# A change to a kernel

A Trainium2 kernel in raw Bass. Each change is traced through the code before it is run; then its result is given, and at the end why.

## The inputs

From the reference program:

~~~python
D_MODEL = 2048
BATCH = 1
SEQ = 256
DEPTH = 1
GRID_W = 64
CTX_LEN = 256
F32 = jnp.float32
N_BRANCH = 4
RMS_EPS = 1e-6
CONV_DIM = 512
CONV_WIDTH = 31
LN_EPS = 1e-5
SSD_HEADS = 12
SSD_HEAD_DIM = 64
SSD_DIM = SSD_HEADS * SSD_HEAD_DIM
SSD_GROUPS = 4
SSD_STATE = 128
SSD_CONV = 5
SSD_CHUNK = 128
SSD_XBC = SSD_DIM + 2 * SSD_GROUPS * SSD_STATE
SSD_IN = SSD_DIM + SSD_XBC + 2 * SSD_HEADS
FOURIER_GROUPS = 4
FOURIER_GROUP_DIM = 128
FOURIER_DIM = FOURIER_GROUPS * FOURIER_GROUP_DIM
RWKV_HEADS = 8
RWKV_HEAD_DIM = 64
RWKV_DIM = RWKV_HEADS * RWKV_HEAD_DIM
DECAY_LORA = 64
ICL_LORA = 64
GATE_LORA = 128
GN_EPS = 64e-5
RWKV_IN = 3 * RWKV_DIM + 2 * DECAY_LORA + ICL_LORA + GATE_LORA
RWKV_OFFSETS = [RWKV_DIM, 2 * RWKV_DIM, 3 * RWKV_DIM, 3 * RWKV_DIM + DECAY_LORA, 3 * RWKV_DIM + 2 * DECAY_LORA, 3 * RWKV_DIM + 2 * DECAY_LORA + ICL_LORA]
REC_IN = SSD_IN + RWKV_IN
IN_DIM = REC_IN + 2 * CONV_DIM + FOURIER_DIM + N_BRANCH * D_MODEL
D_FF = 4 * D_MODEL
def setup_inputs(seed=0):
    out = dict(first_inputs(seed))
    for name, value in second_inputs(seed + 1).items():
        if name != "x":
            out[name + "_2"] = value
    return out
def setup_inputs(seed=0):
    import zlib
    import numpy as np
    out = dict(_drawn_inputs(seed))
    spreads = {}
    factors = {'rwkv_k_k': 3.94,
     'b_ada_2': 8.0,
     'g_mix_2': 7.969,
     'b_f_2': 3.07,
     'pool_scale_2': 8.0,
     'lru_conv_b_2': 200.0,
     'lru_wa_2': 6.148,
     'lru_ba_2': 200.0,
     'lru_bi_2': 200.0,
     'lru_lambda_2': 2.819,
     'g_ffn_2': 7.356,
     'ffn_conv_b_2': 53.02}
    for name, (base, spread) in spreads.items():
        noise = np.random.default_rng([zlib.crc32(name.encode()), seed]).standard_normal(out[name].shape)
        drawn = base * np.exp(spread * noise) if base else spread * noise
        out[name] = __import__('jax').numpy.asarray(drawn.astype(out[name].dtype))
    for name, factor in factors.items():
        out[name] = (out[name] * factor).astype(out[name].dtype)
    return out
~~~

## The kernel

This version passes the check below. Parts that the changes do not touch are left out, as marked.

~~~python
from contextlib import ExitStack
import numpy as np
import concourse.bass as bass
from concourse import mybir
ALU = mybir.AluOpType
ACT = mybir.ActivationFunctionType
AX = mybir.AxisListType
F32 = mybir.dt.float32
F32R = mybir.dt.float32r
P = 128
D = 2048
T = 256
KT = D // P
TT = T // P
GRID_W = 64
ROWS = T // GRID_W
CONV, CONV_TAPS = 512, 31
SSD_H, SSD_P, SSD_G, SSD_N, SSD_TAPS = 12, 64, 4, 128, 5
SSD_DIM = SSD_H * SSD_P
SSD_XBC = SSD_DIM + 2 * SSD_G * SSD_N
SSD_IN = SSD_DIM + SSD_XBC + 2 * SSD_H
RW_H, RW_N, RW_DIM = 8, 64, 512
# ... lines 23 to 38 left out
CT = CONV // P
ST = SSD_DIM // P
FT = FFT // P
RT = RW_DIM // P
XT_TILES = SSD_XBC // P
SLOTS = 4
G_SLOTS = 2
UNIT = KT * P
PARTS2 = (16, 16, 12)
BO_K = CT + ST + FT + RT
def offsets(sizes):
    out, at = {}, 0
# ... lines 51 to 72 left out
SMALLS, SMALL_N = offsets([("w_aldt", KT * 88), ("w2", RW_DIM), ("a2", RW_DIM), ("g2", RW_DIM)])
SMALLS2, SMALL2_N = offsets([("wf", KT * AH), ("pool_w", 4 * P), ("lru_wa", 4 * P), ("lru_wi", 4 * P)])
def shape_constants():
# ... lines 76 to 92 left out
    for s in LEVELS:
        pair = (i // (2 * s) == t // (2 * s)) & (i // s != t // s)
# ... lines 95 to 109 left out
class Own:
    def __init__(self, eng, sem):
        self.eng, self.sem, self.n = eng, sem, 0
    def step(self, ins):
        ins.then_inc(self.sem, 1)
        self.n += 1
    def settle(self, back=0):
        if self.n > back:
            self.eng.wait_ge(self.sem, self.n - back)
class Banks:
    def __init__(self, full, free):
        self.full, self.free, self.used = full, free, [0] * len(full)
    def take(self, bank, n=1):
        first = self.used[bank]
        self.used[bank] += n
        return bank, first
def branch_kernel(nc, x_t, ctx_t, vecs, consts, smalls, smalls2, c_rows, mod_u, mod_r, ada_r, conv_u, ssd_u, rw_u, gate_u, bo_u, wo_u,
                  mlp_u, in2_u, out2_u, ffn_u, down2_u, out_t):
    ctx = ExitStack()
    with ctx:
        def sb(name, shape):
            return ctx.enter_context(nc.sbuf_tensor(name, shape, F32))
        def sem(name):
            return ctx.enter_context(nc.semaphore(name))
        def sb_and_parts(name, shape):
            with nc.sbuf_tensor(name, shape, F32) as plain:
                pass
# ... lines 137 to 143 stand in the diff
        rows_buf, c_row = rows4[:, 0:G_SLOTS, :], rows4[:, G_SLOTS:, :]
        g_acc = sb("g_acc", [P, G_SLOTS])
        csT = sb("csT", [P, KT, 2])
        modT = sb("modT", [P, 32, 2])
        modx = sb("modx", [P, 64])
        adaT = sb("adaT", [P, 96])
        coef = sb("coef", [P, 6 * KT])
        WORK = (nc.sbuf_bytes_remaining // 4) // 8 * 8 - 8
        work, work_parts = sb_and_parts("work", [P, WORK])
        ps = ctx.enter_context(nc.psum_tensor("ps", [P, 8, 512], F32))
# ... lines 154 to 156 left out
        def vec(name, a=0, b=None):
            o, n = VECS[name]
            return V[:, o + a:o + (n if b is None else b)]
        def eps(i):
            return kc("eps", i, i + 1)
        def w(at, n, **kw):
            v = work[:, at:at + n]
            assert at + n <= WORK, (at, n, WORK)
            if kw:
                names = list(kw)
                v = v.rearrange("p (" + " ".join(names) + " z) -> p " + " ".join(names) + " z", **kw)
            return v
# ... lines 169 to 173 left out
        W0 = BO_K * T
        w_ready = [sem(f"w_ready{s}") for s in range(SLOTS)]
        w_used = sem("w_used")
        bk = Banks([sem(f"bank_full{b}") for b in range(8)], [sem(f"bank_free{b}") for b in range(8)])
        pe_done = sem("pe_done")
        dve_done = sem("dve_done")
        act_done = sem("act_done")
        pool_done = sem("pool_done")
        vecs_in, x_in, consts_in, smalls_in = sem("vecs_in"), sem("x_in"), sem("consts_in"), sem("smalls_in")
        def full(eng, use):
            eng.wait_ge(bk.full[use[0]], use[1] + 1)
        def emptied(use, ins):
            ins.then_inc(bk.free[use[0]], 1)
        def evacuated(eng, use):
            eng.wait_ge(bk.free[use[0]], use[1] + 1)
        def acquire(pe, use, it=None, k=0):
            if it is not None:
                pe.wait_ge(bk.free[use[0]], it * k + use[1])
            elif use[1] > 0:
                pe.wait_ge(bk.free[use[0]], use[1])
        def unit_done(eng, u, it=0, k=0):
            eng.wait_ge(w_used, u + 1 + (it * k if k else 0))
        units = [0]
# ... lines 197 to 200 left out
        def slot(n):
            return ring[:, n % SLOTS, :]
        def fetch(sp, src, at, n, size=UNIT):
            def one(j, it, wait):
                u = at + j
                if wait:
                    sp.wait_ge(w_used, u - SLOTS + 1 + (4 * it if it is not None else 0))
                i = j if it is None else j + 4 * it
                sp.dma_start(slot(u)[:, 0:size], src[i][:, 0:size]).then_inc(w_ready[u % SLOTS], 16)
            first = 0
            if at < SLOTS:
                for j in range(SLOTS):
                    one(j, None, False)
                first = SLOTS
            if n - first >= 8:
                rounds = (n - first) // 4
# ... lines 217 to 222 left out
        def unit_ready(pe, u, it=0):
# ... lines 224 to 232 left out
        row_free, col_done = sem("row_free"), sem("col_done")
        c_row_in, c_row_sig, c_row_silu = (sem(n) for n in ("c_row_in", "c_row_sig", "c_row_silu"))
        ADA0 = 64
# ... lines 236 to 255 left out
        def column(dve, dst, bias, row, tile, k, it=None, step=0):
            j = tile % G_SLOTS
            off = it * step if it is not None else 0
            dve.wait_ge(rows_ready[j], off * 16 // G_SLOTS + 16 * (tile // G_SLOTS + 1) if it is None else
                        it * (16 * step // G_SLOTS) + 16 * (tile // G_SLOTS + 1))
            dve.wait_ge(col_done, off + tile + 1)
            dve.tensor_tensor_reduce(rows_buf[:, j, :], rows_buf[:, j, :], c_row[:, row, :], 1.0, 0.0, ALU.mult, ALU.add,
                                     g_acc[:, j:j + 1]).then_inc(row_free, 1)
            dve.wait_ge(row_free, off + tile + G_SLOTS + 1)
            dve.tensor_tensor(dst[:, bass.ds(off + k, 1)], g_acc[:, j:j + 1], bias[:, bass.ds(off + k, 1)], ALU.add).then_inc(col_done, 1)
# ... lines 266 to 273 left out
            def scalar(act, own):
                act.dma_start(V[:, :], vecs).then_inc(vecs_in, 16)
                act.dma_start(xT[:, :, :], x_t).then_inc(x_in, 16)
                act.dma_start(ctxT, ctx_t).then_inc(x_in, 16)
                act.dma_start(K[:, :], consts).then_inc(consts_in, 16)
                act.wait_ge(vecs_in, 16)
                act.activation(csT[:, :, :].rearrange("p k c -> p (k c)"), vec("c"), ACT.Sigmoid).then_inc(c_sig, 1)
            def vector(dve, own):
                dve.sem_inc(row_free, G_SLOTS)
                dve.sem_inc(col_done, G_SLOTS)
                dve.wait_ge(c_sig, 1)
                flat = csT[:, :, :].rearrange("p k c -> p (k c)")
                dve.tensor_tensor(flat, flat, vec("c"), ALU.mult).then_inc(c_silu, 1)
            def tensor(pe, own):
                pe.wait_ge(c_silu, 1)
                mod_pair(pe, None)
                with pe.Fori(1, 4) as it:
                    mod_pair(pe, it)
# ... lines 292 to 356 left out
        def gemm_pair(pe, u, rhs, outs, uses, it=None, k=0, step=0):
            for o in range(2):
                unit_ready(pe, u + o, it * (step // SLOTS) if it is not None else 0)
                if o < len(uses):
                    acquire(pe, uses[o], it, k)
                for kt in range(KT):
                    mm = pe.matmul(outs[o], wtile(u + o, kt), rhs(kt), start=kt == 0, stop=kt == KT - 1)
                mm.then_inc(w_used, 1)
        def main_rhs(kt):
# ... lines 366 to 368 left out
        def pair(b):
            return [ps[:, b, 0:T], ps[:, b, T:]]
# ... lines 371 to 387 left out
        conv_ready = sem("conv_ready")
        use_f1 = [bk.take(3 + g) for g in range(FT)]
        use_f2 = [bk.take(3 + g) for g in range(2)]
# ... lines 391 to 429 left out
            def scalar(act, own):
                for n in range(6):
                    unit_done(act, seg_cf + 2 * n + 1)
                    i = n % 2 * 2
                    dst, f = ((sgT, ACT.Sigmoid), (valT, ACT.Copy), (ufT, ACT.Copy))[n // 2]
                    emptied(cf_use[n], act.activation(flat(dst[:, i:i + 2, :]), ps[:, n % 2, :], f))
                for g in range(FT):
                    full(act, use_f1[g])
                    emptied(use_f1[g], act.activation(z1[:, g, :, :].rearrange("p l n -> p (l n)"), ps[:, 3 + g, :], ACT.Copy))
                for h in range(2):
                    full(act, use_f2[h])
                    emptied(use_f2[h], act.activation(flat(fftT[:, 2 * h:2 * h + 2, :]), ps[:, 3 + h, :], ACT.Copy))
# ... lines 442 to 698 left out
        xdd_ready, st_ready, m_ready, y_ready, yz_ready, ysq, ssd_ready = (sem(n) for n in (
# ... lines 700 to 702 left out
        class SsdScan:
# ... lines 704 to 778 left out
            def vector(dve, own):
# ... lines 780 to 784 left out
                for n in range(3):
# ... lines 786 to 793 left out
                    for d in range(2):
                        a = ORDER[d][n][0]
                        first = (0, 1)[d]
# ... lines 797 to 868 left out
        R0 = W0
# ... lines 870 to 872 left out
        G0 = R0 + 4608
# ... lines 874 to 886 left out
        y_tok = xflat[:, 3 * RT * T:].rearrange("p (a n) -> p a n", a=TT)
# ... lines 888 to 914 left out
        class RwIn:
# ... lines 916 to 1001 left out
            def vector(dve, own):
# ... lines 1003 to 1047 left out
                for j in range(RT):
                    rt = (rt_r, t1_r)[j % 2]
# ... lines 1050 to 1064 left out
        def d_mem(d):
# ... lines 1066 to 1069 left out
            free = WORK - SMALL_N + SMALLS["a2"][0]
# ... lines 1071 to 1075 left out
        ROUNDS = [(j, half) for j in range(RT) for half in (1, 0)]
# ... lines 1077 to 1079 left out
        rounds = []
        next_z = [aux() for _ in range(2)]
        for r, (j, half) in enumerate(ROUNDS):
# ... lines 1083 to 1126 left out
        class RwScan:
            def tensor(pe, own):
                pe.wait_ge(lora_ready, 1)
                def decays(r):
                    j, half = ROUNDS[r]
# ... lines 1132 to 1439 left out
            def gpsimd(pool, own):
                pool.wait_ge(consts_in, 16)
                for r, (j, half) in enumerate(ROUNDS):
                    u = rounds[r]
                    if r:
                        for d in range(2):
                            evacuated(pool, rounds[r - 1]["s"][-1][d])
# ... lines 1447 to 1452 left out
                        pool.tensor_tensor(Tt, Tt, ident_da(), ALU.add).then_inc(rsem["t_init"][h], 1)
                    for n, s in enumerate(LEVELS[2:]):
                        for h in range(2):
# ... lines 1456 to 1464 stand in the diff
                pe.wait_ge(gn_y, 1)
                for n in range(2 * TT):
                    a, q = n // 2, n % 2
                    use = use_gt[n]
                    acquire(pe, use)
# ... lines 1470 to 1476 stand in the diff
                            evacuated(dve, u["y"][h])
                y3 = y_tok.rearrange("p a (h n) -> p (a h) n", n=RW_N)
                sq3 = gsq.rearrange("p a (h n) -> p (a h) n", n=RW_N)
                s, m, v, rt = (gn[:, i].rearrange("p a h -> p (a h)") for i in range(4))
                own.step(dve.tensor_reduce(s, y3, AX.X, ALU.add))
                own.settle()
                own.step(dve.tensor_scalar(m, s, 1.0 / RW_N, None, ALU.mult))
                own.settle()
                own.step(dve.tensor_tensor(y3, y3, heads_bc(m, RW_N), ALU.subtract))
                own.settle()
# ... lines 1487 to 1506 stand in the diff
                    emptied(use_gt[n], act.activation(yT[:, 2 * q:2 * q + 2, blk4(a)],
                                                      ps[:, use_gt[n][0], 0:2 * P].rearrange("p (i t) -> p i t", i=2), ACT.Copy))
                for n in range(2 * TT):
                    evacuated(act, use_gt[n])
                for j in range(RT):
                    act.activation(yT[:, j, :], yT[:, j, :], ACT.Identity, bias=vec("rln_b", j, j + 1), scale=vec("rln_g", j, j + 1))\
# ... lines 1513 to 1605 stand in the diff
        nsq, nrs, nadd, hsc, hrd = (sem(n) for n in ("norm_squares", "norm_root", "x_added", "h2_scaled", "h2_ready"))
        norms, squares_done = [0], [0]
        NPAIR = KT // 2
        class Rms:
            def __init__(self, src, ready, squares=None, step=2):
                self.src, self.ready = src, ready
                self.squares = hT[:, :, 0:T] if squares is None else squares
                norms[0] += 1
                self.k = norms[0]
                self.step, self.first = step, squares_done[0]
                squares_done[0] += KT // step
                self.use = aux()
            def tensor(self, pe):
                acquire(pe, self.use)
                for kt in range(KT):
                    if kt % self.step == 0:
                        pe.wait_ge(nsq, self.first + kt // self.step + 1)
                    mm = pe.matmul(ps[:, self.use[0], 0:T], kc("ones"), self.squares[:, kt, :], start=kt == 0, stop=kt == KT - 1)
                mm.then_inc(bk.full[self.use[0]], 1)
            def scalar(self, act, squared=False):
                if not squared:
                    for n in range(NPAIR):
                        self.ready(act, n)
                        both = slice(2 * n, 2 * n + 2)
                        act.activation(self.squares[:, both, :], self.src[:, both, :], ACT.Square).then_inc(nsq, 1)
                full(act, self.use)
                emptied(self.use, act.activation(rtn, ps[:, self.use[0], 0:T], ACT.Sqrt, bias=eps(EPS_RMS), scale=1.0 / D))
            def vector(self, dve):
                evacuated(dve, self.use)
                dve.reciprocal(rtn, rtn).then_inc(nrs, 1)
                dve.wait_ge(nrs, self.k)
        def add_scaled(dve, own, src, col):
            for kt in range(KT + 1):
                if kt < KT:
                    own.step(dve.tensor_tensor(src[:, kt, :], src[:, kt, :], rtn, ALU.mult))
                if kt:
                    own.settle(1 if kt < KT else 0)
                    t = kt - 1
                    dve.scalar_tensor_tensor(xT[:, t, :], src[:, t, :], col[:, t:t + 1], xT[:, t, :], ALU.mult, ALU.add).then_inc(nadd, 1)
        def scale_split(dve, k, col, shift):
            lag = 2
            for n in range(KT + lag):
                if n < KT:
                    dve.scalar_tensor_tensor(hT[:, n, 0:T], xT[:, n, :], col[:, n:n + 1], rtn, ALU.mult, ALU.mult).then_inc(hsc, 1)
                if n >= lag:
                    t = n - lag
                    dve.wait_ge(hrd, k * KT + t + 1)
                    dve.scalar_tensor_tensor(h_low[:, t, :], hT[:, t, 0:T], shift[:, t:t + 1], h_high[:, t, :].bitcast(F32), ALU.add, ALU.subtract)\
                        .then_inc(x_split, 1)
        def shift_round(act, k, shift):
# ... lines 1656 to 1670 stand in the diff
                own.step(dve.tensor_copy(high[:, n:n + 4, :], x[:, n:n + 4, :]))
                own.settle()
                dve.tensor_tensor(low[:, n:n + 4, :], x[:, n:n + 4, :], high[:, n:n + 4, :].bitcast(F32), ALU.subtract).then_inc(x_split, 4)
        def unit_products(pe, u, use, x, off=0, it=None, k=0, kts=KT, split=None, ready=None):
            both, top, low_half = x
            b = use[0]
            pe.wait_ge(w_split, off + (u - SPLIT0 + 1))
            acquire(pe, use, it, k)
            for kt in range(kts):
# ... lines 1680 to 1683 left out
                columns = slice(kt * P, (kt + 1) * P)
                high, low = w_high[:, u % SLOTS, columns], ring_parts[:, u % SLOTS, columns]
                if kt == 0:
                    pe.matmul(ps[:, b, :], high, both(kt), start=True, stop=False)
# ... lines 1688 to 1691 left out
            mm.then_inc(w_used, 1)
        FIRST, SECOND = slice(0, T), slice(T, 2 * T)
        h_low, h_high = hT_parts[:, :, 0:T], hT_parts[:, :, T:]
# ... lines 1695 to 1702 left out
        def small_out(act, u, b, dst, half, half_out, off=0):
            unit_done(act, u, off, 1)
            act.activation(dst, ps[:, b:b + 1, half], ACT.Copy).then_inc(half_out, 1)
        def large_add(dve, n, b, dst, half, half_out):
            dve.wait_ge(half_out, n)
            dve.tensor_tensor(dst, dst, ps[:, b:b + 1, half], ALU.add).then_inc(bk.free[b], 1)
        def width_done(eng, use):
            for b in range(2):
                eng.wait_ge(bk.free[b], use[b][1] + KT // 2)
        seg_wo = segment(KT)
        use_wo = [bk.take(b, KT // 2) for b in range(2)]
        yT1 = w(W0, KT * T, a=KT)
        sq1 = w(W0 + KT * T, KT * T, a=KT)
        rms_y1 = Rms(yT1, None, sq1, 1)
        rms_x1 = Rms(xT[:, :, :], lambda e, n: e.wait_ge(nadd, 2 * n + 2))
        smallw2 = w(WORK - T - SMALL2_N, SMALL2_N)
        smalls2_in, wo_half = sem("smalls2_in"), sem("wo_half")
# ... lines 1720 to 1726 stand in the diff
                rms_y1.tensor(pe)
                rms_x1.tensor(pe)
            def scalar(act, own):
                act.wait_ge(col_done, G_SLOTS + ADA0 + 96)
                for n in range(AHEAD_ACT):
                    round_unit(act, seg_wo + n)
                with act.Fori(0, KT // 4) as it:
                    for j in range(4):
                        small_out(act, seg_wo + j, j % 2, yT1[:, bass.ds(it * 4 + j, 1), :], SECOND, wo_half, it * 4)
                        act.wait_ge(bk.free[j % 2], it * 2 + (use_wo[j % 2][1] + j // 2 + 1))
                        act.activation(sq1[:, bass.ds(it * 4 + j, 1), :], yT1[:, bass.ds(it * 4 + j, 1), :], ACT.Square).then_inc(nsq, 1)
                        round_unit(act, seg_wo + j + AHEAD_ACT, it * 4)
                rms_y1.scalar(act, squared=True)
# ... lines 1740 to 1749 stand in the diff
                        large_add(dve, it * 4 + (j + 1), j % 2, yT1[:, bass.ds(it * 4 + j, 1), :], FIRST, wo_half)
                rms_y1.vector(dve)
                dve.wait_ge(x_in, 48)
                add_scaled(dve, own, yT1, gn1)
                rms_x1.vector(dve)
                scale_split(dve, 0, gsc2, modx[:, KT:2 * KT])
        QUARTERS = KF // KT
        seg_mlp = segment(QUARTERS * 2 * KT)
        use_mlp = [bk.take(b, QUARTERS * KT) for b in range(2)]
        act_parts = work_parts[:, 0:2 * KT * T].rearrange("p (a t) -> p a t", a=KT)
# ... lines 1760 to 1762 left out
        up_half, sqr_done, act_split, act_hi, y2_part = (sem(n) for n in ("up_half", "sqr_done", "act_split", "act_hi", "y2_part"))
        rms_y2 = Rms(yT2, lambda e, n: [e.wait_ge(bk.free[b], use_mlp[b][1] + QUARTERS * KT - KT // 2 + n + 1) for b in range(2)])
        def add_down(dve, n, b, y, part):
            dve.tensor_tensor(y, y, ps[:, b:b + 1, FIRST], ALU.add).then_inc(part, 1)
            dve.wait_ge(part, n)
            dve.tensor_tensor(y, y, ps[:, b:b + 1, SECOND], ALU.add).then_inc(bk.free[b], 1)
        class Mlp:
            def sync(sp):
                fetch(sp, mlp_u, seg_mlp, QUARTERS * 2 * KT)
            def tensor(pe, own):
                with pe.Fori(0, QUARTERS) as q:
                    for n in range(2 * KT):
                        def hidden_ready(kt):
                            if n == KT and kt in (0, KT - 2, KT - 1):
                                pe.wait_ge(act_split, q * KT + (2 + (KT - 2 if kt == 0 else kt + 1)))
                        x = low_then_high(hT_parts) if n < KT else low_then_high(act_parts)
                        unit_products(pe, seg_mlp + n, (n % 2, use_mlp[n % 2][1] + n // 2), x, q * (2 * KT), q, KT,
                                      split=KT if n == 0 else None, ready=hidden_ready)
                rms_y2.tensor(pe)
            def scalar(act, own):
                act.wait_ge(nadd, KT)
                with act.Fori(0, QUARTERS) as q:
                    for n in range(2 * KT):
                        if n < KT:
                            act.wait_ge(act_split, q * KT + (n + 1))
                            small_out(act, seg_mlp + n, n % 2, rl[:, n % 2:n % 2 + 1, :], FIRST, up_half, q * (2 * KT))
                            act.wait_ge(sqr_done, q * KT + (n + 1))
                            act.activation(act_high[:, n:n + 1, :], rl[:, n % 2:n % 2 + 1, :], ACT.Copy).then_inc(act_hi, 1)
                        round_unit(act, seg_mlp + n + AHEAD_ACT, q * (2 * KT))
                rms_y2.scalar(act)
            def vector(dve, own):
# ... lines 1794 to 1796 left out
                dve.sem_inc(act_split, 2)
                with dve.Fori(0, QUARTERS) as q:
                    for n in range(2 * KT):
# ... lines 1800 to 1802 left out
                        if n < KT:
                            r = rl[:, b:b + 1, :]
                            large_add(dve, q * KT + (n + 1), b, r, SECOND, up_half)
                            dve.wait_ge(bk.free[b], q * KT + (use_mlp[b][1] + n // 2 + 1))
                            dve.scalar_tensor_tensor(r, r, 0.0, r, ALU.max, ALU.mult).then_inc(sqr_done, 1)
                            dve.wait_ge(act_hi, q * KT + (n + 1))
                            dve.tensor_tensor(act_low[:, n:n + 1, :], r, act_high[:, n:n + 1, :].bitcast(F32), ALU.subtract).then_inc(act_split, 1)
# ... lines 1810 to 1819 left out
        in2_half = sem("in2_half")
# ... lines 1821 to 1823 left out
        rms_x2 = Rms(xT[:, :, :], lambda e, n: e.wait_ge(nadd, KT + 2 * n + 2))
# ... lines 1825 to 1844 left out
            def scalar(act, own):
                rms_x2.scalar(act)
                shift_round(act, 1, adaT[:, 0:KT])
                with act.Fori(0, 9) as it:
                    for j in range(4):
                        small_out(act, seg_in2 + j, j % 2, u2[:, bass.ds(it * 4 + j, 1), :], FIRST, in2_half, it * 4)
                        round_unit(act, seg_in2 + j + AHEAD_ACT, it * 4)
            def vector(dve, own):
                own.step(dve.scalar_tensor_tensor(gmix, adaT[:, KT:2 * KT], 1.0, vec("g_mix"), ALU.add, ALU.mult))
                own.step(dve.scalar_tensor_tensor(gffn, adaT[:, 4 * KT:5 * KT], 1.0, vec("g_ffn"), ALU.add, ALU.mult))
                own.settle()
                rms_x2.vector(dve)
                scale_split(dve, 1, gmix, adaT[:, 0:KT])
                with dve.Fori(0, 9) as it:
                    for j in range(4):
                        rest_unit(dve, seg_in2 + j + AHEAD_DVE, it * 4)
                        large_add(dve, it * 4 + (j + 1), j % 2, u2[:, bass.ds(it * 4 + j, 1), :], SECOND, in2_half)
# ... lines 1862 to 2130 left out
        y3 = w(0, KT * T, a=KT)
        rms_x3 = Rms(xT[:, :, :], lambda e, n: e.wait_ge(nadd, 2 * KT + 2 * n + 2))
# ... lines 2133 to 2147 left out
        out2_half, gate_half, upr_half, gpad_zero, gconv, gsilu, gmul, ghi, gact, gtap, y4_part, out_done = (sem(n) for n in (
            "out2_half", "gate_half", "upr_half", "gpad_zero", "gconv", "gsilu", "gmul", "ghi", "gact", "gtap", "y4_part", "out_done"))
        rms_x4 = Rms(xT[:, :, :], lambda e, n: e.wait_ge(nadd, 3 * KT + 2 * n + 2))
        taps2 = vec("ffn_cw").rearrange("p (a k) -> p a k", k=FFN_TAPS)
        class Ffn2:
            def sync(sp):
                fetch(sp, out2_u, seg_out2, KT)
                first = 0
                for n, tiles in enumerate(PARTS2):
                    fetch(sp, ffn_u[2 * first:2 * (first + tiles)], seg_ffn[n], 2 * tiles)
                    fetch(sp, down2_u[KT * n:KT * (n + 1)], seg_dn[n], KT, size=tiles * P)
                    first += tiles
                for n in range(0, KT, 4):
                    sp.wait_ge(out_done, n + 4)
                    sp.dma_start(out_t[:, n:n + 4, :], y3[:, n:n + 4, :]).then_inc(x_in, 16)
                sp.wait_ge(x_in, 48 + KT // 4 * 16)
            def tensor(pe, own):
                to_width(pe, seg_out2, use_out2, high_then_low(hT_parts), 3 * KT)
                rms_x3.tensor(pe)
                done = 2
                for n, tiles in enumerate(PARTS2):
                    with pe.Fori(0, tiles // 2) as it:
# ... lines 2170 to 2176 left out
                    with pe.Fori(0, KT // 4) as it:
                        for j in range(4):
                            unit_products(pe, seg_dn[n] + j, (j % 2, use_dn[n][j % 2][1] + j // 2), low_then_high(act_parts), it * 4, it, 2, kts=tiles,
                                          ready=hidden_ready if j == 0 else None)
                rms_x4.tensor(pe)
            def scalar(act, own):
# ... lines 2183 to 2189 left out
                first = 0
                for n, tiles in enumerate(PARTS2):
                    def hidden(it, begin=False, end=False):
                        for r in range(2):
# ... lines 2194 to 2198 left out
                            if not (begin and r == 0):
                                act.wait_ge(gmul, at)
                                act.activation(act_high[:, bass.ds(it * 2 + (r - 1), 1), :], gcv[:, 1 - r:2 - r, :], ACT.Copy).then_inc(ghi, 1)
# ... lines 2202 to 2209 left out
                    act.wait_ge(gmul, first + tiles)
                    act.activation(act_high[:, tiles - 1:tiles, :], gcv[:, 1:2, :], ACT.Copy).then_inc(ghi, 1)
# ... lines 2212 to 2219 left out
            def vector(dve, own):
# ... lines 2221 to 2231 left out
                for kt in range(KT):
                    dve.scalar_tensor_tensor(xT[:, kt, :], y3[:, kt, :], adaT[:, 2 * KT + kt:2 * KT + kt + 1], xT[:, kt, :], ALU.mult, ALU.add).then_inc(nadd, 1)
                own.step(dve.memset(gpad.rearrange("p r t -> p (r t)"), 0.0))
                own.settle()
                dve.sem_inc(gpad_zero, 1)
# ... lines 2237 to 2239 left out
                dve.sem_inc(gact, 2)
                dve.wait_ge(nadd, 3 * KT)
                own.settle()
                first = 0
                for n, tiles in enumerate(PARTS2):
# ... lines 2245 to 2252 left out
                    def hidden(it, begin=False, end=False):
                        for r in range(2):
# ... lines 2255 to 2260 left out
                            dve.wait_ge(bk.free[0], it * 2 + (use_ffn[n][0][1] + r + 1))
# ... lines 2262 to 2283 left out
                    if n:
                        for b in range(2):
                            dve.wait_ge(bk.free[b], use_dn[n - 1][b][1] + KT // 2)
# ... lines 2287 to 2297 left out
                for kt in range(KT):
                    dve.scalar_tensor_tensor(xT[:, kt, :], y4[:, kt, :], adaT[:, 5 * KT + kt:5 * KT + kt + 1], xT[:, kt, :], ALU.mult, ALU.add).then_inc(nadd, 1)
                rms_x4.vector(dve)
                for kt in range(KT):
                    dve.scalar_tensor_tensor(y3[:, kt, :], xT[:, kt, :], vec("final_g", kt, kt + 1), rtn, ALU.mult, ALU.mult).then_inc(out_done, 1)
        with nc.Block() as block:
# ... lines 2304 to 2315 left out
            def _(pe):
                own = Own(pe, pe_done)
                Mod.tensor(pe, own)
                Norm0.tensor(pe, own)
                ConvFft.tensor(pe, own)
                SsdIn.tensor(pe, own)
# ... lines 2322 to 2328 stand in the diff
                In2.tensor(pe, own)
                Mix2.tensor(pe, own)
                Ffn2.tensor(pe, own)
            @block.scalar
            def _(act):
# ... lines 2334 to 2336 left out
                ConvFft.scalar(act, own)
                ConvFft.scalar_norm(act, own)
                SsdIn.scalar(act, own)
# ... lines 2340 to 2346 stand in the diff
                In2.scalar(act, own)
                Mix2.scalar(act, own)
                Ffn2.scalar(act, own)
            @block.vector
            def _(dve):
# ... lines 2352 to 2354 left out
                ConvFft.vector(dve, own)
                ConvFft.vector_norm(dve, own)
                SsdIn.vector(dve, own)
# ... lines 2358 to 2364 stand in the diff
                In2.vector(dve, own)
                Mix2.vector(dve, own)
                Ffn2.vector(dve, own)
# ... lines 2368 to 2386 left out
def lay_out(i):
# ... lines 2388 to 2429 left out
        at, n = SMALLS[name]
# ... lines 2431 to 2436 left out
    gates = w_in[:, gt:].reshape(D, 4, KT // 2, 2 * P).transpose(0, 2, 1, 3).reshape(D, -1)
# ... lines 2438 to 2441 left out
    first = 0
# ... lines 2443 to 2445 left out
    return dict(
        x_t=tokens_last(i["x"]), ctx_t=tokens_last(i["ctx"]), vecs=vecs, consts=shape_constants(), smalls=smalls, smalls2=smalls2,
# ... lines 2448 to 2452 left out
        gate_u=by_units(gates), bo_u=by_units(bo, 2 * P), wo_u=by_units(i["w_o"][0]), mlp_u=mlp,
# ... lines 2454 to 2466 left out
~~~

## The check

Each version is built for the chip and then run in the instruction-level simulator with its race detector on. The run must end, and the outputs must be finite and agree with the reference within bounds. A version can fail by a data race, a semaphore race, a deadlock, NaN or inf, wrong values, a read of memory that it has not written, or a refusal by the build. The simulator fills memory that was never written with NaN and refuses most reads of bytes that still belong to an earlier tile.

## Change 1, to the kernel above

~~~diff
--- before.py
+++ after.py
@@ -137,7 +137,7 @@
             return plain, ctx.enter_context(nc.sbuf_tensor(name + "_parts", shape, F32R))
         ring, ring_parts = sb_and_parts("ring", [P, SLOTS, UNIT])
         hT, hT_parts = sb_and_parts("hT", [P, KT, 2 * T])
-        xT = sb("xT", [P, KT, T])
+        xT, xT_parts = sb_and_parts("xT", [P, KT, T])
         K = sb("K", [P, CONST_N])
         V = sb("V", [P, VEC_N])
         rows4, w_high = sb_and_parts("rows4", [P, SLOTS, UNIT])
@@ -1456,9 +1456,10 @@
                             full(pool, u["lev"][n][0][h])
                             pool.tensor_tensor(da(BIG[h][4]), da(BIG[h][0]), mask_da(f"lev{s}_"), ALU.mult).then_inc(rsem["q_ready"][h], 1)
         use_gt = [aux() for _ in range(2 * TT)]
-        gn = w(G0, 4 * TT * RW_H).rearrange("p (i a h) -> p i a h", i=4, a=TT)
-        gsq = w(G0 + 64, TT * RW_DIM, a=TT)
-        yT = w(G0 + 64 + TT * RW_DIM, RT * T, a=RT)
+        GN0 = R0 + 2048
+        gn = w(GN0, 4 * TT * RW_H).rearrange("p (i a h) -> p i a h", i=4, a=TT)
+        gsq = w(GN0 + 64, TT * RW_DIM, a=TT)
+        yT = w(GN0 + 64 + TT * RW_DIM, RT * T, a=RT)
         gn_sq, gn_rt, gn_y, yt_aff, rw_ready = (sem(n) for n in ("gn_sq", "gn_rt", "gn_y", "yt_aff", "rw_ready"))
         class RwOut:
             def tensor(pe, own):
@@ -1470,7 +1471,7 @@
                     for i in range(2):
                         mm = pe.transpose(ps[:, use[0], blk4(i)], y_tok[:, a, blk4(2 * q + i)], kc("ident"))
                     mm.then_inc(bk.full[use[0]], 1)
-            def vector(dve, own):
+            def vector_sums(dve, own):
                 for h in range(2):
                     for u in rounds:
                         if u["y"]:
@@ -1487,20 +1488,25 @@
                 own.step(dve.tensor_tensor(sq3, y3, y3, ALU.mult))
                 own.settle()
                 dve.tensor_reduce(v, sq3, AX.X, ALU.add).then_inc(gn_sq, 1)
+            def vector_scaled(dve, own):
+                y3 = y_tok.rearrange("p a (h n) -> p (a h) n", n=RW_N)
+                rt = gn[:, 3].rearrange("p a h -> p (a h)")
                 dve.wait_ge(gn_rt, 1)
                 own.step(dve.reciprocal(rt, rt))
                 own.settle()
                 dve.tensor_tensor(y3, y3, heads_bc(rt, RW_N), ALU.mult).then_inc(gn_y, 1)
+            def vector_out(dve, own):
                 for j in range(RT):
                     dve.wait_ge(yt_aff, j + 1)
                     own.step(dve.tensor_tensor(yT[:, j, :], yT[:, j, :], bonusT[:, j, :], ALU.add))
                     own.settle()
                     dve.tensor_tensor(rwT[:, j, :].rearrange("p (r w) -> p w r", r=ROWS), yT[:, j, :].rearrange("p (w r) -> p w r", r=ROWS),
                                       gT[:, j, :].rearrange("p (w r) -> p w r", r=ROWS), ALU.mult).then_inc(rw_ready, 1)
-            def scalar(act, own):
+            def scalar_root(act, own):
                 v, rt = (gn[:, i].rearrange("p a h -> p (a h)") for i in (2, 3))
                 act.wait_ge(gn_sq, 1)
                 act.activation(rt, v, ACT.Sqrt, bias=eps(EPS_GN), scale=1.0 / RW_N).then_inc(gn_rt, 1)
+            def scalar_out(act, own):
                 for n in range(2 * TT):
                     a, q = n // 2, n % 2
                     full(act, use_gt[n])
@@ -1513,93 +1519,154 @@
                         .then_inc(yt_aff, 1)
         PAIRS2 = KT // 2
         seg_merge = segment(8 * PAIRS2)
-        bo_buf = [w(W0 + n * BO_K * 2 * P, BO_K * 2 * P, k=BO_K) for n in range(2)]
-        gates = [w(W0 + 2 * BO_K * 2 * P + n * 8 * T, 8 * T, b=4) for n in range(2)]
+        MERGE_END = seg_merge + 8 * PAIRS2
+        bo_buf = w(W0, BO_K * 2 * P, k=BO_K)
+        gates = w(W0 + BO_K * 2 * P, 8 * T, b=4)
+        M0 = W0 + BO_K * 2 * P + 8 * T
+        m_all = w(M0, KT * T, a=KT)
+        H0 = M0 + KT * T
+        assert H0 + UNIT <= WORK
         use_gate = [bk.take(b, 2 * PAIRS2) for b in range(2)]
         use_bo = [bk.take(3 + b, PAIRS2) for b in range(4)]
-        bo_ready = [sem(f"bo_ready{n}") for n in range(2)]
+        bo_ready = sem("bo_ready")
         merged = sem("merged")
         BRANCHES = ((convT, CT), (ssdT, ST), (fftT, FT), (rwT, RT))
+        h_hi, h_split = sem("h_hi"), sem("h_split")
+        def merge_unit(p, b, o=0):
+            return seg_merge + 8 * p + 2 * b + o
+        def gate_use(p, b):
+            return b % 2, use_gate[b % 2][1] + 2 * p + b // 2
+        def unit_high(u):
+            if u >= MERGE_END:
+                return w_high[:, u % SLOTS, :]
+            if u % SLOTS == 2:
+                return w_high[:, 2, :]
+            if u % SLOTS == 3:
+                return work_parts[:, H0:H0 + UNIT]
+            i = u % SLOTS
+            if u < seg_merge + SLOTS:
+                return work_parts[:, M0 + i * UNIT:M0 + (i + 1) * UNIT]
+            half = KT // 2
+            return xT_parts[:, i * half:(i + 1) * half, :].rearrange("p k t -> p (k t)")
         class Merge:
             def sync(sp):
-                def a_pair(jj, it, first):
+                for p in range(PAIRS2):
                     for b in range(4):
                         for o in range(2):
-                            n = 2 * (4 * jj + b) + o
-                            u = seg_merge + n
-                            sp.wait_ge(w_used, it * 16 + (u - SLOTS + 1))
-                            sp.dma_start(slot(u), gate_u[it * 16 + n]).then_inc(w_ready[u % SLOTS], 16)
+                            u = merge_unit(p, b, o)
+                            sp.wait_ge(w_used, u - SLOTS + 1)
+                            sp.dma_start(slot(u), gate_u[u - seg_merge]).then_inc(w_ready[u % SLOTS], 16)
                         if b == 1:
-                            if first:
+                            if p:
+                                sp.wait_ge(bk.full[6], use_bo[3][1] + p)
+                            else:
                                 sp.wait_ge(rw_ready, RT)
-                                if jj == 0:
-                                    sp.dma_start(xT[:, :, :], x_t).then_inc(x_in, 16)
-                            else:
-                                sp.wait_ge(bk.full[6], it * 2 + (use_bo[3][1] + jj - 1))
-                            sp.dma_start(bo_buf[jj].rearrange("p k n -> p (k n)"), bo_u[it * 2 + jj]).then_inc(bo_ready[jj], 16)
-                a_pair(0, 0, True)
-                a_pair(1, 0, True)
-                with sp.Fori(1, PAIRS2 // 2) as it:
-                    for jj in range(2):
-                        a_pair(jj, it, False)
+                            sp.dma_start(bo_buf.rearrange("p k n -> p (k n)"), bo_u[p]).then_inc(bo_ready, 16)
+                sp.wait_ge(w_used, MERGE_END - SLOTS + 2)
+                sp.wait_ge(w_used, MERGE_END - 2)
+                sp.dma_start(xT[:, :, :], x_t).then_inc(x_in, 16)
             def tensor(pe, own):
-                with pe.Fori(0, PAIRS2 // 2) as it:
-                    for jj in range(2):
-                        for b in range(4):
-                            n = 4 * jj + b
-                            gemm_pair(pe, seg_merge + 2 * n, main_rhs, pair(n % 2), [(n % 2, use_gate[n % 2][1] + n // 2)], it=it, k=4, step=16)
-                        if jj == 0:
-                            pe.wait_ge(conv_ready, CT)
-                            evacuated(pe, use_f2[1])
-                            pe.wait_ge(ssd_ready, ST)
-                            pe.wait_ge(rw_ready, RT)
-                        pe.wait_ge(bo_ready[jj], it * 16 + 16)
-                        at = 0
-                        for b, (src, kts) in enumerate(BRANCHES):
-                            acquire(pe, (3 + b, use_bo[b][1] + jj), it, 2)
-                            for o in range(2):
-                                for kt in range(kts):
-                                    mm = pe.matmul(ps[:, 3 + b, o * T:(o + 1) * T], bo_buf[jj][:, at + kt, o * P:(o + 1) * P], src[:, kt, :],
-                                                   start=kt == 0, stop=kt == kts - 1)
-                            mm.then_inc(bk.full[3 + b], 1)
-                            at += kts
+                for p in range(PAIRS2):
+                    for b in range(4):
+                        use = gate_use(p, b)
+                        acquire(pe, use)
+                        for o in range(2):
+                            u = merge_unit(p, b, o)
+                            pe.wait_ge(w_split, u - SPLIT0 + 1)
+                            for kt in range(KT):
+                                if u == seg_merge and kt % 4 == 0:
+                                    pe.wait_ge(h_split, kt // 4 + 1)
+                                columns = slice(kt * P, (kt + 1) * P)
+                                high, low = unit_high(u)[:, columns], ring_parts[:, u % SLOTS, columns]
+                                out = ps[:, use[0], o * T:(o + 1) * T]
+                                pe.matmul(out, high, h_high[:, kt, :], start=kt == 0, stop=False)
+                                pe.matmul(out, high, h_low[:, kt, :], start=False, stop=False)
+                                mm = pe.matmul(out, low, h_high[:, kt, :], start=False, stop=kt == KT - 1)
+                            mm.then_inc(w_used, 1)
+                        if p == 0 and b == 0:
+                            RwOut.tensor(pe, own)
+                    if p == 0:
+                        pe.wait_ge(conv_ready, CT)
+                        evacuated(pe, use_f2[1])
+                        pe.wait_ge(ssd_ready, ST)
+                        pe.wait_ge(rw_ready, RT)
+                    pe.wait_ge(bo_ready, p * 16 + 16)
+                    at = 0
+                    for b, (src, kts) in enumerate(BRANCHES):
+                        use = (3 + b, use_bo[b][1] + p)
+                        acquire(pe, use)
+                        for o in range(2):
+                            for kt in range(kts):
+                                mm = pe.matmul(ps[:, 3 + b, o * T:(o + 1) * T], bo_buf[:, at + kt, o * P:(o + 1) * P], src[:, kt, :],
+                                               start=kt == 0, stop=kt == kts - 1)
+                        mm.then_inc(bk.full[3 + b], 1)
+                        at += kts
             def scalar(act, own):
-                act.wait_ge(rw_ready, RT)
-                with act.Fori(0, PAIRS2 // 2) as it:
-                    for jj in range(2):
-                        act.wait_ge(merged, it * 2 + (jj + 1))
-                        for b in range(4):
-                            n = 4 * jj + b
-                            unit_done(act, seg_merge + 2 * n + 1, it, 16)
-                            act.activation(gates[jj][:, b, :], ps[:, n % 2, :], ACT.Sigmoid).then_inc(bk.free[n % 2], 1)
+                for h in range(2):
+                    evacuated(act, rounds[-1]["y"][h])
+                round_unit(act, seg_merge)
+                for n in range(0, KT, 4):
+                    act.activation(h_high[:, n:n + 4, :], hT[:, n:n + 4, 0:T], ACT.Copy).then_inc(h_hi, 1)
+                for n in range(1, AHEAD_ACT):
+                    round_unit(act, seg_merge + n)
+                RwOut.scalar_root(act, own)
+                for p in range(PAIRS2):
+                    act.wait_ge(merged, p)
+                    for b in range(4):
+                        for o in range(2):
+                            u = merge_unit(p, b, o)
+                            if u == seg_merge + 1:
+                                continue
+                            if u + AHEAD_ACT < MERGE_END:
+                                round_unit(act, u + AHEAD_ACT)
+                        unit_done(act, merge_unit(p, b, 1))
+                        emptied(gate_use(p, b), act.activation(gates[:, b, :], ps[:, b % 2, :], ACT.Sigmoid))
+                        if p == 0 and b == 0:
+                            RwOut.scalar_out(act, own)
+                            act.wait_ge(rw_ready, RT)
+                            round_unit(act, seg_merge + 1 + AHEAD_ACT)
             def gpsimd(pool, own):
                 fetch_rows(pool, ada_r, ADA0, 96)
             def vector(dve, own):
-                dve.sem_inc(merged, 2)
-                with dve.Fori(0, PAIRS2 // 2) as it:
-                    for jj in range(2):
-                        for n in range(12):
-                            column(dve, adaT, vec("ada_b"), 1, ADA0 + 12 * jj + n, 12 * jj + n, it, 24)
-                        for b in range(2):
-                            dve.wait_ge(bk.free[b], it * 4 + (use_gate[b][1] + 2 * jj + 2))
-                        for b in range(4):
-                            dve.wait_ge(bk.full[3 + b], it * 2 + (use_bo[b][1] + jj + 1))
-                            g = gates[jj][:, b, :]
-                            dve.tensor_tensor(g, g, ps[:, 3 + b, :], ALU.mult).then_inc(bk.free[3 + b], 1)
-                        for b in range(4):
-                            dve.wait_ge(bk.free[3 + b], it * 2 + (use_bo[b][1] + jj + 1))
-                        g = gates[jj].rearrange("p b (o t) -> p b o t", o=2)
-                        dve.tensor_tensor(g[:, 0], g[:, 0], g[:, 1], ALU.add).then_inc(merge_sum, 1)
-                        dve.wait_ge(merge_sum, it * 4 + (2 * jj + 1))
-                        dve.tensor_tensor(g[:, 0], g[:, 0], g[:, 2], ALU.add).then_inc(merge_sum, 1)
-                        dve.wait_ge(merge_sum, it * 4 + (2 * jj + 2))
-                        dve.tensor_tensor(m_pairs[:, it * 2 + jj], g[:, 0], g[:, 3], ALU.add).then_inc(merged, 1)
-                dve.wait_ge(col_done, G_SLOTS + ADA0 + 96)
+                RwOut.vector_sums(dve, own)
+                rest_unit(dve, seg_merge)
+                for n in range(0, KT, 4):
+                    dve.wait_ge(h_hi, n // 4 + 1)
+                    dve.tensor_tensor(h_low[:, n:n + 4, :], hT[:, n:n + 4, 0:T], h_high[:, n:n + 4, :].bitcast(F32), ALU.subtract).then_inc(h_split, 1)
+                for n in range(1, AHEAD_DVE):
+                    rest_unit(dve, seg_merge + n)
+                RwOut.vector_scaled(dve, own)
+                m_pairs = m_all.rearrange("p (j o) t -> p j o t", o=2)
+                for p in range(PAIRS2):
+                    for b in range(4):
+                        for o in range(2):
+                            u = merge_unit(p, b, o) + AHEAD_DVE
+                            if u == seg_merge + 1 + AHEAD_ACT:
+                                RwOut.vector_out(dve, own)
+                            if u < MERGE_END:
+                                rest_unit(dve, u)
+                            for n in range(2 - o):
+                                i = 12 * p + 3 * b + 2 * o + n
+                                column(dve, adaT, vec("ada_b"), 1, ADA0 + i, i)
+                    for b in range(4):
+                        use = (3 + b, use_bo[b][1] + p)
+                        full(dve, use)
+                        if b < 2:
+                            evacuated(dve, gate_use(p, 2 + b))
+                        g = gates[:, b, :]
+                        emptied(use, dve.tensor_tensor(g, g, ps[:, 3 + b, :], ALU.mult))
+                    for b in range(4):
+                        evacuated(dve, (3 + b, use_bo[b][1] + p))
+                    g = gates.rearrange("p b (o t) -> p b o t", o=2)
+                    dve.tensor_tensor(g[:, 0], g[:, 0], g[:, 1], ALU.add).then_inc(merge_sum, 1)
+                    dve.wait_ge(merge_sum, 2 * p + 1)
+                    dve.tensor_tensor(g[:, 0], g[:, 0], g[:, 2], ALU.add).then_inc(merge_sum, 1)
+                    dve.wait_ge(merge_sum, 2 * p + 2)
+                    dve.tensor_tensor(m_pairs[:, p], g[:, 0], g[:, 3], ALU.add).then_inc(merged, 1)
                 own.step(dve.tensor_tensor(gn1, modx[:, 0:KT], vec("norm_g", KT, 2 * KT), ALU.mult))
                 own.step(dve.scalar_tensor_tensor(gsc2, modx[:, 2 * KT:3 * KT], 1.0, vec("norm_g", 2 * KT, 3 * KT), ALU.add, ALU.mult))
                 own.step(dve.tensor_tensor(gn3, modx[:, 3 * KT:4 * KT], vec("norm_g", 3 * KT, 4 * KT), ALU.mult))
                 own.settle()
-        m_pairs = hT[:, :, T:].rearrange("p (j o) t -> p j o t", o=2)
         merge_sum = sem("merge_sum")
         gn1, gsc2, gn3 = coef[:, 2 * KT:3 * KT], coef[:, 3 * KT:4 * KT], coef[:, 4 * KT:5 * KT]
         rtn = w(WORK - T, T)
@@ -1656,15 +1723,15 @@
             for kt in range(KT):
                 act.wait_ge(hsc, k * KT + kt + 1)
                 act.activation(h_high[:, kt, :], hT[:, kt, 0:T], ACT.Identity, bias=shift[:, kt:kt + 1]).then_inc(hrd, 1)
-        SPLIT0 = units[0]
+        SPLIT0 = seg_merge
         hi_done, w_split, x_split = sem("hi_done"), sem("w_split"), sem("x_split")
         AHEAD_ACT, AHEAD_DVE = 3, 2
         def round_unit(act, u, off=0, size=UNIT):
             act.wait_ge(w_ready[u % SLOTS], 16 * (u // SLOTS + 1) + off * (16 // SLOTS))
-            act.activation(w_high[:, u % SLOTS, 0:size], slot(u)[:, 0:size], ACT.Copy).then_inc(hi_done, 1)
+            act.activation(unit_high(u)[:, 0:size], slot(u)[:, 0:size], ACT.Copy).then_inc(hi_done, 1)
         def rest_unit(dve, u, off=0, size=UNIT):
             dve.wait_ge(hi_done, off + (u - SPLIT0 + 1))
-            dve.tensor_tensor(ring_parts[:, u % SLOTS, 0:size], slot(u)[:, 0:size], w_high[:, u % SLOTS, 0:size].bitcast(F32), ALU.subtract)\
+            dve.tensor_tensor(ring_parts[:, u % SLOTS, 0:size], slot(u)[:, 0:size], unit_high(u)[:, 0:size].bitcast(F32), ALU.subtract)\
                 .then_inc(w_split, 1)
         def split_x(dve, own, x, high, low):
             for n in range(0, KT, 4):
@@ -1720,7 +1787,7 @@
         class Mix:
             def sync(sp):
                 fetch(sp, wo_u, seg_wo, KT)
-                sp.wait_ge(merged, 2 + PAIRS2)
+                sp.wait_ge(merged, PAIRS2)
                 sp.dma_start(smallw2, smalls2).then_inc(smalls2_in, 16)
             def tensor(pe, own):
                 to_width(pe, seg_wo, use_wo, high_then_low(hT_parts), 0)
@@ -1740,10 +1807,10 @@
                 rms_x1.scalar(act)
                 shift_round(act, 0, modx[:, KT:2 * KT])
             def vector(dve, own):
-                dve.wait_ge(merged, 2 + PAIRS2)
+                dve.wait_ge(merged, PAIRS2)
                 for n in range(AHEAD_DVE):
                     rest_unit(dve, seg_wo + n)
-                split_x(dve, own, hT[:, :, T:], h_low, h_high)
+                split_x(dve, own, m_all, h_low, h_high)
                 with dve.Fori(0, KT // 4) as it:
                     for j in range(4):
                         rest_unit(dve, seg_wo + j + AHEAD_DVE, it * 4)
@@ -2322,7 +2389,6 @@
                 SsdScan.tensor(pe, own)
                 RwIn.tensor(pe, own)
                 RwScan.tensor(pe, own)
-                RwOut.tensor(pe, own)
                 Merge.tensor(pe, own)
                 Mix.tensor(pe, own)
                 Mlp.tensor(pe, own)
@@ -2340,7 +2406,6 @@
                 SsdScan.scalar(act, own)
                 RwIn.scalar(act, own)
                 RwScan.scalar(act, own)
-                RwOut.scalar(act, own)
                 Merge.scalar(act, own)
                 Mix.scalar(act, own)
                 Mlp.scalar(act, own)
@@ -2358,7 +2423,6 @@
                 SsdScan.vector(dve, own)
                 RwIn.vector(dve, own)
                 RwScan.vector(dve, own)
-                RwOut.vector(dve, own)
                 Merge.vector(dve, own)
                 Mix.vector(dve, own)
                 Mlp.vector(dve, own)
~~~

### Trace

1. Inventory by hunk.
 - `xT` gains the F32R view `xT_parts`.
 - `gn`, `gsq` and `yT` move from `G0` to `GN0 = R0 + 2048`.
 - `RwOut.vector` becomes sums, scaled and out; `RwOut.scalar` becomes root and out.
 - `Merge` is unrolled over 8 pairs, with one `bo_buf`, one `gates`, `m_all`, `H0`, `unit_high`, split weights and split h. `bo_ready` becomes one semaphore; `h_hi` and `h_split` are new; `merged` loses its seed of 2.
 - `SPLIT0` becomes `seg_merge`, and `round_unit`/`rest_unit` use `unit_high`.
 - `Mix` waits for `merged` at 8 and splits `m_all`. The three `RwOut` calls leave the block.

2. Layout of `work` in fp32 words. `BO_K` = 4+6+4+4 = 18, so `W0` = `R0` = 4608. `bo_buf` is 4608..9216, `gates` 9216..11264, `m_all` 11264..15360, and the H0 unit 15360..17408. The old second `gates` ended at 4608+9216+4096 = 17920 under the assert in `w`, so `H0 + UNIT <= WORK` holds. `GN0` = 6656: `gn` to 6720, `gsq` to 7744, `yT` to 8768. The old place, 9216..11328, would have met `gates`; the new one does not. The lines placing `gT`, `bonusT` and the scan's last temporaries are left out.

3. Does `bo_buf` land on live `yT`? Sync runs `sp.wait_ge(rw_ready, RT)` before the p=0 load, and the last `rw_ready` follows every read of `yT`. For p>0 it waits `bk.full[6]` at `use_bo[3][1] + p`, the count raised by pair p-1's last branch matmul. Matmuls complete in program order (the Trainium skill's TensorE page), so earlier branches have finished reading too.

4. `unit_high`, first four units: seg+0 uses M0..M0+2048, seg+1 the next 2048, seg+2 `w_high[:, 2, :]`, seg+3 H0, taking `seg_merge` as a multiple of 4 (its sum is partly left out). `w_high` overlays `rows4`: rows 0 and 1 are `rows_buf`, row 2 is c_row 0, row 3 is c_row 1. The merge's `column(..., 1, ...)` reads c_row 1 and both row buffers. Row 2 alone is used by weights, so the live rows stay intact.

5. Units seg+4 and seg+5 go to xT words 0..2048 and 2048..4096. `y_tok` starts at 3·4·256 = 3072. Can seg+5 erase it before the transposes? ACT at p=0 rounds seg+3, skips at seg+1, does the sigmoid, runs `RwOut.scalar_out`, waits `rw_ready` at RT, and only then rounds seg+4. Seg+5 is later. All RwOut readers have ended.

6. Rounding order and counts. ACT emits 0,1,2 in the prologue, then 3, 4 (postponed), 5, and so on; at index 60 it emits 63, and 61..63 add none. That is 64 in order, so `hi_done` u-SPLIT0+1 is right. DVE emits 0,1, then 2 at index 0, 3 at index 1, `vector_out` and 4 at index 2, and finally 63 at index 61. `seg_wo` follows at count 65, as the new `SPLIT0` demands.

7. Overwrite of high parts: rounding u waits `w_ready`, whose DMA waited `w_used` at u-3, meaning u-4 was multiplied. Slots 2 and 3 repeat every four units; slots 0 and 1 repeat in xT from seg+8. A middle trip, seg+32 over seg+28, is covered alike. DVE's low part goes in place into the ring before PE reads, behind `w_split`.

8. Possible circular wait at the start. Sync loads seg..seg+3, then stops at `rw_ready`. PE needs `w_split` 1,2 and `h_split` 1..4. ACT rounds 0, copies four h groups, rounds 1 and 2, then waits `gn_sq`. DVE does sums (raising `gn_sq`), rest 0, the h residuals, rest 1, then waits `gn_rt`. PE finishes seg and seg+1 and waits `gn_y`. ACT's seg+3 is already loaded. DVE does rest 2 and 3 and three columns, then `vector_out`; ACT gets `unit_done` and supplies `yt_aff`. No one needs seg+4 before `rw_ready`, so this chain runs out.

9. Pair boundary: ACT waits `merged` at p before writing `gates`. At the end of p-1 DVE needs units 0 and 1 of p rounded; ACT has rounded through 2 there. Unit 2's DMA precedes sync's wait on bank 6. DVE can finish p-1. The last pair guards both look-aheads with `< MERGE_END`.

10. Gate banks: `gate_use` yields first+2p+b//2 on bank b%2, 16 uses as taken. For p=7, b=3 that is first+15. DVE's b=0 waits gate 2 and b=1 waits gate 3, which cover gates 0 and 1. In PSUM, the second half's `start=True` clears bits for the bank, but the first half is complete and its data remain (the Trainium skill's PSUM page). The three products per kt start and stop once.

11. h: `h_high` is hT_parts T:, which the old kernel held free only from `m_pairs` time; it is now written before RwOut ends. Does another RwOut operand live there? The definitions of `bonusT` and `gT` are left out, so this cannot be tested. `h_low` overwrites hT 0:T element for element after `h_hi`, and nothing printed in Merge needs the original afterwards. Both formats are F32R tiles written by ACT and DVE, legal for the matmul. The product omits only low×low, a small term.

12. Early ACT writes at M0 and H0 depend on the scan being finished. ACT waits `evacuated` for both last `y` heads. Whether Pool or DVE tails still use those words is decided in omitted lines.

13. Columns: per pair 4×(2+1) = 12, indices 0..95 in order. The removed DVE wait for `col_done` at 2+64+96 guarded `modx` and `adaT`. The last column waits `tile + 1` = 160, which covers all 64 modx tiles for `gn1`. For adaT's tail, ACT in Mix waits 162 before rounding `seg_wo`, and DVE's `rest_unit` waits `hi_done` 65. That restores the edge.

14. Reload of xT: `w_used` ≥ MERGE_END-2 means MERGE_END-4 and MERGE_END-3, the last slot-0 and slot-1 units, are done. The duplicate wait is harmless. `x_in` still reaches 48.

15. Mix: `sq1` is 8704..12800 and overlaps `m_all`. ACT writes it only after `bk.free`, raised by DVE's `large_add`, after `split_x`. Does `smallw2` at WORK-T-SMALL2_N reach below 15360 while `split_x` reads? `AH` and the exact `WORK` are not printed; WORK is at least 17920, and a small AH keeps it above. Weights at H0 are dead once `merged` is 8. `yT1` 4608..8704 touches only the spent `bo_buf`.

16. `bo_ready` sees one DMA in flight, and `merged`, `hi_done`, `w_split` and `h_split` each have one incrementing engine. No semaphore race appears. Semaphore count grows by one net.

17. Weighing: the printed lines close every ordering tested. The riskiest new access is the xT high unit over `y_tok`, closed by `act.wait_ge(rw_ready, RT)` before `round_unit(act, seg_merge + 1 + AHEAD_ACT)`. What stays open is unseen scan memory under GN0, M0, H0 and hT's upper half. A pass is forecast; if it fails, a data race there is likeliest.

Verdict before the run: it passes the check (chance of passing: 74 in 100).

### Result

The version failed with a data race.

~~~text
RaceCondition: Single-core race (core 0)
WRITE(xT) without proper synchronization with prior op READ(xT_parts) which is DVE instruction #1664, but this WRITE is only synchronized with DVE instructions through #1660. The current op is SDMA packets on HWDGE queue of SP (qSPDynamicHW) engines 0,1,2,3,4,5,6,7,8,9,10,11,12,13,14,15 (#150 on engine 0).
Prior Instruction I-17762 : DVE TensorTensor wait:S[hi_done]>=63 out=[dt.float32r@ring_parts_set:[[8192, 128], [1, 2048]]] in=[dt.float32@ring_set:[[8192, 128], [1, 2048]], dt.float32@xT_parts_set:[[4096, 128], [1, 2048]]] op=AluOpType.subtract  update:S[w_split]++1
Current Instruction I-394 :  SP DMACopy wait:S[w_used]>=140 out=[dt.float32@xT_set:[[4096, 128], [1, 4096]]] in=[dt.float32@in_x_t_set:[[4096, 128], [1, 4096]]] queue=qSPDynamicHW mode=Copy oob_is_err=True cce_op=AluOpType.bypass single_packet=False ant_dge_precooked=True  update:S[x_in]+=16
~~~

## Trying a fix

The message sets the `xT` reload (SP, `w_used` ≥ 140) against a DVE residual (`hi_done` ≥ 63) that reads `xT_parts`. Both printed waits come to `MERGE_END - 2`, so `MERGE_END` is 142 and `seg_merge` is 78, which is 2 modulo `SLOTS`, not 0 as step 4 assumed. Count 63 belongs to unit 78 + 62 = 140, slot 0; unit 141 has slot 1. `unit_high` keeps both in `xT_parts`. Count 140 proves only units through 139, so step 14 released the reload too early; the change's two waits set this off. The reload must follow unit 141's products: count 142. Waiting on `w_used` covers ACT's writes, DVE's reads through `w_split`, and PE's own reads; waiting on `w_split` alone would miss PE. No other printed wait depends on that alignment.

~~~diff
--- before.py
+++ after.py
@@ -1563,6 +1563,5 @@
                                 sp.wait_ge(rw_ready, RT)
                             sp.dma_start(bo_buf.rearrange("p k n -> p (k n)"), bo_u[p]).then_inc(bo_ready, 16)
-                sp.wait_ge(w_used, MERGE_END - SLOTS + 2)
-                sp.wait_ge(w_used, MERGE_END - 2)
+                sp.wait_ge(w_used, MERGE_END)
                 sp.dma_start(xT[:, :, :], x_t).then_inc(x_in, 16)
             def tensor(pe, own):
~~~

Count 142 follows the last multiplications of units 140 and 141, and each of those follows its rounding and residual, so every use of `xT_parts` precedes the reload. All gate units and the last `bo_buf` load are already issued, and no look-ahead in `Merge` needs a `seg_wo` unit, so no circular wait arises. Counts and space stay unchanged. The remaining risk is a later fault in `Mix`, chiefly `smallw2` against `m_all`, whose distance rests on sizes not printed. Chance of passing: 83 in 100.

The patched version passed the check.

The pass confirms that waiting for `w_used` at `MERGE_END` clears the race, and no later fault, such as the feared `smallw2` overlap, was reported; the patched version was not run on a chip. The patch cures the fault, since 142 is the first count that covers unit 141. If SP runs `Mix.sync` after `Merge.sync`, which lines left out decide, the wait also holds the first `wo_u` fetches, although their own slots permit counts from 139.

## Why change 1 failed

The deciding rule comes from the code: a reload has to wait for the last use of the buffer by any engine, and `unit_high` picks that buffer by the absolute `u % SLOTS`. Before the change no weights lived in `xT`, so `rw_ready` was enough for the reload.

The fault could also strike on a chip (not run): x could replace weights before the matmuls, or ACT's rounding could overwrite x.

The trace in hindsight. Step 4 went wrong with "taking `seg_merge` as a multiple of 4". Step 14 built on it: "the last slot-0 and slot-1 units, are done". That the duplicate wait is harmless is true; the count itself is too low. Units 138 and 139, which it took for the last of slots 0 and 1, have remainders 2 and 3.

The printed shapes suggest the offset: 32 `modT` tiles, 12 conv and Fourier units, 20 from `SSD_IN` less its 24 columns, and 14 from `RWKV_IN` less 64, where `w_aldt` likely takes those 88. The sum is 78, which the message confirms. Testing all four remainders would also have exposed that the wait depends on alignment.

Step 4's map shifts: 78 uses `w_high[:, 2, :]`, 79 uses H0, 80 and 81 use M0. Step 5's first `xT` units are 84 and 85, not seg+4 and seg+5; its ordering still holds. Step 7's `xT` reuse starts at seg+10, not seg+8. Step 17 named the early overwrite of `y_tok` as riskiest, not the reload, and its sentence "the printed lines close every ordering tested" is false for the reload that step 14 tested.

To carry over. When a ring unit's storage is chosen by its absolute index modulo the slot count, compute the segment's start remainder and the last unit in the reused buffer. Then check that the wait before the reload covers every engine's last use of that unit.
